# A change to a kernel

A Trainium2 kernel in raw Bass. Each change is traced through the code before it is run; then its result is given, and at the end why.

## The inputs

From the reference program:

~~~python
D_MODEL = 1024
BATCH = 1
SEQ = 1024
DEPTH = 1
CHUNK = 64
NORM_EPS = 1e-6
HG_HEADS = 4
HG_DK = 128
HG_DV = 128
HG_KEY = HG_HEADS * HG_DK
HG_VAL = HG_HEADS * HG_DV
GLA_HEADS = 4
GLA_DK = 64
GLA_DV = 128
GLA_KEY = GLA_HEADS * GLA_DK
GLA_VAL = GLA_HEADS * GLA_DV
GLA_RANK = 16
GLA_TAU = 16.0
ML_HEADS = 4
ML_DK = 64
ML_DV = 128
ML_KEY = ML_HEADS * ML_DK
ML_VAL = ML_HEADS * ML_DV
CONV_K = 4
D_MIX = HG_VAL + GLA_VAL + ML_VAL
SEGMENTS = (
    ("hg_q", HG_KEY), ("hg_f", HG_KEY), ("hg_i", HG_VAL), ("hg_z", HG_VAL),
    ("gla_q", GLA_KEY), ("gla_k", GLA_KEY), ("gla_v", GLA_VAL), ("gla_a", GLA_RANK), ("gla_z", GLA_VAL),
    ("ml_q", ML_KEY), ("ml_k", ML_KEY), ("ml_v", ML_VAL), ("ml_i", ML_HEADS), ("ml_f", ML_HEADS),
    ("ml_o", ML_VAL), ("ml_z", ML_VAL),
)
N_IN = (3 * HG_KEY + HG_VAL) - HG_KEY + HG_VAL + (2 * GLA_KEY + 2 * GLA_VAL + GLA_RANK) + (2 * ML_KEY + 3 * ML_VAL + 2 * ML_HEADS)
_first_inputs = first_inputs
RET_HEADS = 4
def setup_inputs(seed=0):
    out = dict(first_inputs(seed))
    for name, value in second_inputs(seed + 1).items():
        if name != "x":
            out[name + "_2"] = value
    for name, value in third_inputs(seed + 2).items():
        if name != "x":
            out[name + "_3"] = value
    return out
def setup_inputs(seed=0):
    import zlib
    import numpy as np
    out = dict(_drawn_inputs(seed))
    spreads = {}
    factors = {}
    for name, (base, spread) in spreads.items():
        noise = np.random.default_rng([zlib.crc32(name.encode()), seed]).standard_normal(out[name].shape)
        drawn = base * np.exp(spread * noise) if base else spread * noise
        out[name] = jnp.asarray(drawn.astype(out[name].dtype))
    for name, factor in factors.items():
        out[name] = (out[name] * factor).astype(out[name].dtype)
    return out
~~~

## The kernel

This version passes the check below. Parts that the changes do not touch are left out, as marked.

~~~python
from contextlib import ExitStack
import numpy as np
import concourse.bass as bass
from concourse import mybir
from concourse.alu_op_type import AluOpType as ALU
ACT = mybir.ActivationFunctionType
F32 = mybir.dt.float32
F32R = mybir.dt.float32r
U32 = mybir.dt.uint32
P = 128
T = 1024
D = 1024
KD = D // P
C = 128
NCH = T // C
# ... lines 16 to 19 left out
    at, out = 0, {}
# ... lines 21 to 24 left out
class Chain:
    def __init__(self, eng, sem, base=0):
        self.eng, self.sem, self.base, self.k = eng, sem, base, 0
    def __call__(self, ins):
        self.k += 1
        ins.then_inc(self.sem, 1)
        self.eng.wait_ge(self.sem, self.base + self.k)
    def ends(self, per):
        assert self.k == per, (self.k, per)
def wait_alone(eng, sem, value, passed):
    eng.wait_ge(sem, value)
    eng.sem_inc(passed, 1)
# ... lines 37 to 40 left out
def flat(ap):
    return ap.rearrange("p a t -> p (a t)")
def chunks(ap, n=NCH):
    return ap.rearrange("p (c t) -> p c t", c=n)
class Stage:
# ... lines 46 to 57 left out
    def sb(self, name, shape, dt=F32):
        return self.ctx.enter_context(self.nc.sbuf_tensor(f"{self.name}_{name}", shape, dt, side=self.side))
    def sem(self, name):
        self.sems.append(self.nc.alloc_semaphore(f"{self.name}_{name}"))
        return self.sems[-1]
# ... lines 63 to 72 left out
def pair(core, n):
    return core.ps[:, n * T:(n + 1) * T]
def project_half(pe, out, w, h, half, m=P, c0=0, nk=KD):
    t = slice(half * 512, half * 512 + 512)
    for k in range(nk):
        ins = pe.matmul(out[0:m, t], w[:, k * P + c0:k * P + c0 + m], h[:, k, t], start=(k == 0), stop=(k == nk - 1))
    return ins
def project_features(pe, out, w, h, m=P, c0=0, nk=KD):
    for half in range(2):
        ins = project_half(pe, out, w, h, half, m, c0, nk)
# ... lines 83 to 86 left out
        ins = pe.matmul(o, h[:, k, c * C:c * C + C], w[:, k * P:k * P + P],
                        start=(k == 0), stop=(k == nk - 1 and bias is None))
    if bias is not None:
        ins = pe.matmul(o, ones[0:1, :], bias, start=False, stop=True)
# ... lines 91 to 93 left out
        ins = project_chunk(pe, out, w, h, c, ones, bias, nk)
# ... lines 95 to 105 left out
    def __init__(self, core, st, name, pair_n, wt, first, places, kinds, ring=2, proj=None, before=0):
        self.proj, self.before = proj, before
        self.core, self.wt, self.first, self.places = core, wt, first, places
# ... lines 109 to 111 left out
        self.stored = [st.sem(f"{name}_stored{s}") for s in range(ring)]
        self.kept = st.sem(name + "_kept")
# ... lines 114 to 120 left out
    def load(self, sp, u):
        fixed = isinstance(u, int)
        for i in range(self.n):
            at = (u * self.n + self.first + i) * P if fixed else sp.snap(u * (self.n * P) + (self.first + i) * P)
            if not fixed or u * self.n + i >= self.ring:
                sp.wait_ge(self.done, u * self.n + (i + 1 - self.ring))
            src = self.wt[at:at + P, :] if fixed else self.wt[bass.ds(at, P), :]
            sp.dma_start(self.w[:, i % self.ring, :], src).then_inc(self.loaded[i % self.ring], 16)
    def multiply(self, pe, u, i, part=0, parts=1):
        s, (layout, _, bias) = i % self.ring, self.kinds[i]
# ... lines 131 to 159 left out
        s, (layout, func, bias) = i % self.ring, self.kinds[i]
# ... lines 161 to 165 left out
        park, first, stride = self.places[i]
        at = u * (stride * P) + first * P
        dst = park[at:at + P, :] if isinstance(u, int) else park[bass.ds(act.snap(at), P), :]
# ... lines 169 to 175 left out
def places(dram, n, first=0):
# ... lines 177 to 182 left out
        loaded = [st.sem(f"x_loaded{s}") for s in range(ring)]
        turned, kept = st.sem("turned"), st.sem("kept")
# ... lines 185 to 208 left out
def rms_norm(core, name, src, gain, dst, eps=NORM_EPS, park=None, halves=None, stream=None, loads=()):
# ... lines 210 to 281 left out
    def __init__(self, st, y, nk, ring, halves=None):
        self.y, self.nk, self.ring = y, nk, ring
        self.y_hi, self.y_lo = halves or [st.sb(n, [P, nk, T], F32R) for n in ("y_hi", "y_lo")]
        self.w = st.sb("w", [P, ring, nk * P])
        self.w_hi, self.w_lo = (st.sb(n, [P, ring, nk * P], F32R) for n in ("w_hi", "w_lo"))
        self.loaded = [st.sem(f"w_loaded{s}") for s in range(ring)]
        self.w_rounded, self.w_cut, self.y_rounded, self.y_cut, self.done, self.passed = (
            st.sem(n) for n in ("w_rounded", "w_cut", "y_rounded", "y_cut", "projected", "cut_passed"))
    def load(self, sp, wt, first, count):
        for s in range(self.ring):
            sp.dma_start(self.w[:, s, :], wt[(first + s) * P:(first + s + 1) * P, :]).then_inc(self.loaded[s], 16)
        with sp.Fori(1, count // self.ring) as i:
            for s in range(self.ring):
                self.load_next(sp, wt, first, i, s)
    def load_next(self, sp, wt, first, i, s):
        at = sp.snap(i * (self.ring * P) + (first + s) * P)
# ... lines 298 to 319 left out
    def round_y(self, act, loaded=None):
        for k in range(self.nk):
            if loaded is not None:
                act.wait_ge(loaded[k], 16)
            act.activation(self.y_hi[:, k, :], self.y[:, k % self.y.shape[1], :], ACT.Copy).then_inc(self.y_rounded, 1)
    def cut_y(self, eng):
        for k in range(self.nk):
            eng.wait_ge(self.y_rounded, k + 1)
            eng.tensor_tensor(self.y_lo[:, k, :], self.y[:, k % self.y.shape[1], :], self.y_hi[:, k, :], ALU.subtract) \
                .then_inc(self.y_cut, 1)
# ... lines 330 to 348 left out
    def __init__(self, core, st, y, nk, wt, dst, pairs=(0, 1), halves=None):
        self.wt, self.dst, self.out = wt, dst, [pair(core, n) for n in pairs]
        self.proj, self.added = SplitProjection(st, y, nk, 2, halves), st.sem("added")
    def load(self, sp):
        self.proj.load(sp, self.wt, 0, KD)
# ... lines 354 to 374 left out
    RING = 2
    def __init__(self, st, wt, y_hi, y_lo):
        self.wt, self.y_hi, self.y_lo = wt, y_hi, y_lo
        self.w = st.sb("w", [P, self.RING, D])
        self.w_hi, self.w_lo = (st.sb(n, [P, self.RING, D], F32R) for n in ("w_hi", "w_lo"))
        self.loaded = [st.sem(f"w_loaded{s}") for s in range(self.RING)]
        self.rounded, self.cut, self.done, self.passed = (st.sem(n) for n in ("w_rounded", "w_cut", "w_done", "w_passed"))
    def load(self, sp, k, u=0, per=0):
        fixed = isinstance(u, int)
        if not fixed or k >= self.RING:
            sp.wait_ge(self.cut, u * per + (k + 1 - self.RING))
        at = (u * per + k) * P if fixed else sp.snap(u * (per * P) + k * P)
        src = self.wt[at:at + P, :] if fixed else self.wt[bass.ds(at, P), :]
        sp.dma_start(self.w[:, k % self.RING, :], src).then_inc(self.loaded[k % self.RING], 16)
    def cut_tile(self, pool, k, u=0, per=0):
        s = k % self.RING
        w, hi, lo = self.w[:, s, :], self.w_hi[:, s, :], self.w_lo[:, s, :]
        if not isinstance(u, int) or k >= self.RING:
            pool.wait_ge(self.done, u * (4 * per) + 4 * (k + 1 - self.RING))
        wait_alone(pool, self.loaded[s], u * (16 * per // self.RING) + 16 * (k // self.RING + 1), self.passed)
        pool.tensor_copy(hi, w).then_inc(self.rounded, 1)
        pool.wait_ge(self.rounded, u * per + (k + 1))
        pool.tensor_tensor(lo, w, hi, ALU.subtract).then_inc(self.cut, 1)
# ... lines 398 to 406 left out
        y_hi, y_lo = halves
        for half in range(2):
# ... lines 409 to 415 left out
    def multiply_part(self, pe, out, k, part, halves, y_cut=None):
        nk = KD // 2
        for n, (half, ky, t, w, y, start, stop) in enumerate(self.passes(k % self.RING, halves, nk, part)):
# ... lines 419 to 426 left out
        for n, (part, (half, _, t, w, y, start, stop)) in enumerate(todo):
# ... lines 428 to 437 left out
        for n, (half, ky, t, w, y, start, stop) in enumerate(self.passes(k % self.RING, halves or (self.y_hi, self.y_lo))):
# ... lines 439 to 451 left out
    def __init__(self, core, st, stream, pair_n, base, before, kinds, places, ring=2):
        self.core, self.stream, self.out, self.slots = core, stream, pair(core, pair_n), 2 * ring
        self.n, self.first, self.per = len(kinds), base + before, before + len(kinds)
        self.kinds, self.places = kinds, places
        self.sb = st.sb("fill_out", [P, 2 * ring, 512])
        self.kept, self.passed = st.sem("fill_kept"), st.sem("fill_passed")
        self.stored = [st.sem(f"fill_stored{s}") for s in range(self.slots)]
# ... lines 459 to 468 left out
        i, half, s = n // 2, n % 2, n % self.slots
        (func, bias), (park, first, stride) = self.kinds[i], self.places[i]
# ... lines 471 to 475 left out
        at = act.snap(u * (stride * P) + first * P)
# ... lines 477 to 486 left out
        sg, first_other, second_other = (st.sb(n, [P, 2, T]) for n in ("sg", "rw", "sb"))
        loaded = [st.sem("loaded0"), st.sem("loaded1")]
        added, gated, g_ready, joined, back_loaded = (st.sem(n) for n in ("added", "gated", "g_ready", "joined", "back_loaded"))
# ... lines 490 to 530 left out
def out_projection(core, name, y, nk, wt, dst, halves=None):
# ... lines 532 to 554 left out
        stored = [st.sem(f"stored{s}") for s in range(ring)]
# ... lines 556 to 587 left out
        self.shifted, self.exped, self.step = st.sem("lb_shifted"), st.sem("lb_exped"), st.sem("lb_step")
# ... lines 589 to 595 left out
    def finish(self, dve):
        step = Chain(dve, self.step)
        dve.wait_ge(self.exped, 1)
        step(dve.reciprocal(self.one[:, :], self.e[:, :]))
        step(dve.tensor_tensor(self.e[:, :], self.e[:, :], self.one[:, :], ALU.mult))
        step(dve.tensor_tensor(self.lb, self.e[:, :], self.e[:, :], ALU.subtract))
        step(dve.tensor_scalar(self.om, self.lb, -1.0, 1.0, ALU.mult, ALU.add))
class Gates:
    H = 4
    def __init__(self, core, st, stream, w_a2, gl, rows_dram, room, scratch):
        self.core, self.stream, self.w_a2, self.gl, self.rows_dram = core, stream, w_a2, gl, rows_dram
        H = self.H
# ... lines 608 to 616 left out
        self.pre, self.out = pair(core, 0), [pair(core, 0), pair(core, 3)]
    def load(self, sp):
        sp.dma_start(self.wa2[64:80, :], self.w_a2).then_inc(self.a2_loaded, 16)
# ... lines 620 to 630 left out
        core, step = self.core, Chain(act, self.act_step)
# ... lines 632 to 634 left out
        step(act.activation(self.mag, self.mag, ACT.Exp, scale=-1.0))
        act.activation(self.mag, self.mag, ACT.Ln, bias=1.0).then_inc(self.softened, 1)
# ... lines 637 to 641 left out
    def finish(self, act):
        act.wait_ge(self.b_ready, 1)
        act.activation(self.eb, self.b, ACT.Exp)
        act.activation(self.m, self.m, ACT.Exp, scale=-1.0)
        act.activation(self.ke, self.ke, ACT.Exp).then_inc(self.exped, 1)
        act.wait_ge(self.exped, 1)
        for n, r in enumerate((self.b, self.ip, self.ke, self.m, self.eb)):
            act.dma_start(self.rows_dram[n * self.H:(n + 1) * self.H, :], r).then_inc(self.stored, 16)
        act.wait_ge(self.stored, 16 * 5)
    def combine(self, dve, freed):
        core, gl, H = self.core, self.gl, self.H
        step = Chain(dve, self.dve_step)
# ... lines 654 to 678 left out
        last = chunks(self.b)[:, :, C - 1:C].to_broadcast([H, NCH, C])
# ... lines 680 to 685 left out
def hg_branch(core, stream, d, gl, level_mask, fill_kinds, fill_places, parts, y, room):
    units, order = 4, ["f", "q", "v", "z"]
# ... lines 688 to 692 left out
    with Stage(core.nc, "hg") as st:
# ... lines 694 to 704 left out
        A, B = [pair(core, 0), pair(core, 1)], pair(core, 2)
# ... lines 706 to 830 left out
            def exponents(l):
                be, bo = level_views(b[:, :], l)
                ee, eo = level_views(ex[:, l % 2, :], l)
                m = 1 << l
                ref = be[:, :, m - 1:m].to_broadcast([P, T // (2 * m), m])
                dve.tensor_tensor(ee, ref, be, ALU.subtract)
                dve.tensor_tensor(eo, bo, ref, ALU.subtract).then_inc(S["expo_ready"], 1)
            def keep(n, u):
                wait_alone(dve, S["level_done"], u * (LEVELS + 1) + (n + 1), S["passed"])
                src, dst = chunks(A[n % 2]), chunks(att[:, :])
                if n == 0:
                    ins = dve.tensor_tensor(dst, src, per_chunk(core.ident[:, :]), ALU.mult)
                else:
                    ins = dve.copy_predicated(dst, bits(level_mask[:, n - 1, :]), src)
                ins.then_inc(S["att_kept"], 1)
                dve.wait_ge(S["att_kept"], u * (LEVELS + 1) + (n + 1))
# ... lines 847 to 890 left out
def gla_branch(core, stream, base, source, gl, level_mask, fill_kinds, fill_places, parts, y):
# ... lines 892 to 895 left out
    with Stage(core.nc, "gla") as st:
# ... lines 897 to 908 left out
        A, B = [pair(core, 0), pair(core, 1)], pair(core, 2)
# ... lines 910 to 1030 left out
            def exponents(l):
                be, bo = level_views(b[:, :], l)
                ee, eo = level_views(ex[:, l % 2, :], l)
                m = 1 << l
                ref = be[:, :, m - 1:m].to_broadcast([P, T // (2 * m), m])
                dve.tensor_tensor(ee, ref, be, ALU.subtract)
                dve.tensor_tensor(eo, bo, ref, ALU.subtract).then_inc(S["expo_ready"], 1)
# ... lines 1038 to 1132 left out
def mlstm_branch(core, stream, base, source, rows_dram, x_park, y, x, y_ml):
    units, nsub, H = 2, 2, 4
    PARTS = [12, 12, 10, 8, 8, 14]
# ... lines 1136 to 1138 left out
    with Stage(core.nc, "ml") as st:
# ... lines 1140 to 1155 left out
        A, B, F = [pair(core, 0), pair(core, 1)], pair(core, 2), pair(core, 3)
# ... lines 1157 to 1162 left out
            def tile(n):
                return source[n * P:(n + 1) * P, :]
# ... lines 1165 to 1203 left out
            def fill(u, part):
                for n in range(ends[part], ends[part + 1]):
                    i = u * tiles + n // 16
                    stream.multiply(pe, F, base + i, begin=n % 16 * 3, end=n % 16 * 3 + 3, free=(S["added"], 2 * i + 1),
                                    y_cut=S["y_cut"] if i == 0 else None)
# ... lines 1209 to 1447 left out
CW = 31
# ... lines 1449 to 1452 left out
    def tile(name, n):
        s = SEG2[name][0] + n * P
        return s, s + P
# ... lines 1456 to 1543 left out
def retention_branch(core, wt, d, halves):
    order = ["q0", "q1", "k0", "k1", "v0", "v1", "v2", "v3", "g0", "g1", "g2", "g3"]
    nt, units, NV = len(order), RH, RDV // P
    with Stage(core.nc, "ret") as st:
# ... lines 1548 to 1563 left out
        A, B = pair(core, 0), [pair(core, 2), pair(core, 3)]
# ... lines 1565 to 1789 left out
class GatedProjection:
# ... lines 1791 to 1797 left out
    def load(self, sp):
# ... lines 1799 to 1825 left out
    def add(self, dve, i, s, accumulate):
        out, sg = flat(self.dst[:, bass.ds(2 * i + s, 1), :]), self.sg[:, s, :]
# ... lines 1828 to 1867 left out
def conv_norm_and_projection(core, uT, gate, stage, *projection):
    with Stage(core.nc, "cnorm") as st:
        gp = GatedProjection(core, st, stage, *projection)
        mean_done, centred, squared, summed, rooted, scaled, activated, dve_step = (st.sem(n) for n in (
# ... lines 1872 to 1932 left out
def block_2(core, d):
    with Stage(core.nc, "b2") as st:
# ... lines 1935 to 1937 left out
        gate = st.sb("gate", [P, KD, T])
# ... lines 1939 to 1949 left out
SBW, SSH, RWW = 512, 16, 512
# ... lines 1951 to 1955 left out
    def tile(name, n):
        s = SEG3[name][0] + n * P
        return s, min(s + P, SEG3[name][1])
# ... lines 1959 to 1967 left out
def columns_3(i):
    cw, cb, mu = i["conv_w_3"][0], i["conv_b_3"][0], i["rw_mu_3"][0]
# ... lines 1970 to 1979 left out
def lay_out_3(i, d):
    rw, sb, ssd = (in_tiles(i["w_in_3"][0], t) for t in tile_order_3())
    y_rw, y_sb, y_ssd, o = (out_tiles(i[n][0]) for n in ("w_out_rw_3", "w_out_sb_3", "w_out_ssd_3", "w_o_3"))
# ... lines 1983 to 1992 left out
def stick_breaking_branch(core, stream, base, y, sb_park, xz_park, gate_park, y_park):
# ... lines 1994 to 1996 left out
    with Stage(core.nc, "sb") as st:
        q_loaded, k_loaded, v_loaded, y_loaded = (st.sem(n + "_loaded") for n in "qkvy")
# ... lines 1999 to 2001 left out
        neg, soft, keep, later, att = (st.sb(n, [P, 2, T]) for n in ("neg", "soft", "keep", "later", "att"))
# ... lines 2003 to 2016 left out
        def _(sp):
            def load(dst, sem, at):
                src = sb_park[at:at + P, :] if isinstance(at, int) else sb_park[bass.ds(at, P), :]
                sp.dma_start(dst, src).then_inc(sem, 16)
# ... lines 2021 to 2117 left out
        def _(dve):
# ... lines 2119 to 2121 left out
            with dve.Fori(0, units) as u:
# ... lines 2123 to 2152 left out
                yo = flat(y[:, bass.ds(u, 1), :])
                dve.tensor_tensor(yo, yo, O, ALU.mult).then_inc(S["unit_free"], 1)
                step.ends(per)
def ssd_gates(core, stream, base, rows_dram, cols, ct, btok, cb):
    H = SSH
    with Stage(core.nc, "ssdgate") as st:
        pre, bt = st.sb("pre", [P, 2, 3 + T]), st.sb("bt", [P, T])
        raw, mag, dt, cs, ec, de = (st.sb(n, [H, T]) for n in ("raw", "mag", "dt", "cs", "ec", "de"))
# ... lines 2161 to 2167 left out
        def _(sp):
# ... lines 2169 to 2171 left out
            sp.dma_start(rows_dram[0:H, :], cs[:, :]).then_inc(stored, 16)
            sp.dma_start(rows_dram[H:2 * H, :], ec[:, :]).then_inc(stored, 16)
            sp.wait_ge(stored, 32)
# ... lines 2175 to 2179 left out
        def _(pe):
# ... lines 2181 to 2188 left out
            pe.wait_ge(activated, 1)
# ... lines 2190 to 2193 left out
            pe.wait_ge(activated, 2)
# ... lines 2195 to 2201 left out
        def _(act):
            step = Chain(act, act_step)
            act.activation(a_head, core.col("a_log", 0)[0:H, :], ACT.Exp).then_inc(a_ready, 1)
            act.wait_ge(mag_ready, 1)
            step(act.activation(mag[:, :], mag[:, :], ACT.Exp, scale=-1.0))
            act.activation(mag[:, :], mag[:, :], ACT.Ln, bias=1.0).then_inc(softened, 1)
            act.wait_ge(stream.done, 4 * (base + 2))
            act.activation(pre[:, 0, 3:3 + T], pair(core, 0), ACT.Copy).then_inc(evacuated, 1)
            act.wait_ge(cs_ready, 1)
            act.activation(ec[:, :], cs[:, :], ACT.Exp)
            act.activation(de[:, :], de[:, :], ACT.Exp).then_inc(exped, 1)
            act.wait_ge(stream.done, 4 * (base + 3))
            act.activation(pre[:, 1, 3:3 + T], pair(core, 1), ACT.Copy).then_inc(evacuated, 1)
            for n, dst in enumerate((bt, ct)):
                act.wait_ge(conv_done, n + 1)
                act.activation(dst[:, :], dst[:, :], ACT.Silu, bias=core.col("ssd_cb", KD + n)).then_inc(activated, 1)
            act.wait_ge(b_turned, 1)
            act.activation(btok[:, :, :], chunks(pair(core, 2)), ACT.Copy).then_inc(b_kept, 1)
        @block.vector
        def _(dve):
            step = Chain(dve, dve_step)
            dve.wait_ge(stream.done, 4 * (base + 1))
            step(dve.tensor_scalar(raw[:, :], pair(core, 2)[0:H, :], core.col("dt_bias", 0)[0:H, :], None, ALU.add))
            dve.scalar_tensor_tensor(mag[:, :], raw[:, :], -1.0, raw[:, :], ALU.mult, ALU.max).then_inc(mag_ready, 1)
            dve.wait_ge(softened, 1)
            step(dve.scalar_tensor_tensor(dt[:, :], raw[:, :], 0.0, mag[:, :], ALU.max, ALU.add))
            dve.wait_ge(a_ready, 1)
            step(dve.tensor_scalar(raw[:, :], dt[:, :], a_head, -1.0, ALU.mult, ALU.mult))
            for c in range(NCH):
                s = slice(c * C, c * C + C)
                ins = dve.tensor_tensor_scan(cs[:, s], raw[:, s], raw[:, s], 0.0, ALU.add, ALU.bypass)
            step(ins)
            last = chunks(cs[:, :])[:, :, C - 1:C].to_broadcast([H, NCH, C])
            dve.tensor_tensor(chunks(de[:, :]), last, chunks(cs[:, :]), ALU.subtract).then_inc(cs_ready, 1)
            step(dve.memset(pre[:, :, 0:3], 0.0))
            for n, dst in enumerate((bt, ct)):
                dve.wait_ge(evacuated, n + 1)
                step(dve.tensor_scalar(dst[:, :], pre[:, n, 0:T], core.col("ssd_cw0", KD + n), None, ALU.mult))
                for j in range(1, 4):
                    ins = dve.scalar_tensor_tensor(dst[:, :], pre[:, n, j:j + T], core.col(f"ssd_cw{j}", KD + n),
                                                   dst[:, :], ALU.mult, ALU.add)
                    if j < 3:
                        step(ins)
                ins.then_inc(conv_done, 1)
            dve.wait_ge(turned, 1)
            dve.tensor_copy(cols[:, :], pair(core, 3)[:, 0:3 * NCH * H])
            for g in range(2):
                dve.wait_ge(prod_done, g + 1)
# ... lines 2250 to 2256 stand in the diff
        xs = st.sb("xs", [P, 2, T])
        xdt, xend = st.sb("xdt", [P, NCH, P]), st.sb("xend", [P, NCH, P])
# ... lines 2259 to 2502 stand in the diff
                        ins = dve.scalar_tensor_tensor(state[r, c + 1, h], state[r, c, h],
                                                       erep[r, sub, c * C + C - 1:c * C + C],
# ... lines 2505 to 2527 stand in the diff
    r, k, v, kk, b, lw, cum, bonus = (F[:, n, :] for n in range(8))
    NL = LEVELS - 1
    with Stage(core.nc, "rw") as st:
        up, yo = st.sb("up", [P, P]), st.sb("yo", [P, T])[:, :]
        raw = st.sb("raw", [P, 1 + T])
        tok = st.sb("tok", [P, 4, NCH, P])
        at, ak = (st.sb(n, [P, T]) for n in ("at", "ak"))
        ab, ar = (st.sb(n, [P, 2, T]) for n in ("ab", "ar"))
        X, (XT, al1) = raw[:, 1:], (st.sb(n, [P, T]) for n in ("XT", "al1"))
        Y, al, tmp = v, (cum, al1), al1
        WT = st.sb("WT", [P, T])
        sa = U0 = st.sb("U0", [P, NCH, 2, 64])
        M = G = st.sb("M", [P, NCH, 64])
        gc = st.sb("gc", [P, NCH])
        S = {n: st.sem(n) for n in (
            "up_loaded", "y_stored", "evacuated", "unit_free", "raw_free", "mixed", "silu_done", "low_done", "low_kept",
            "kk_raw", "squared", "normed", "rooted", "bonus_in", "bonus_done", "cum_ready", "expd", "factors", "turned", "tok_ready",
            "prods", "prods2", "kept", "level_a", "y_done", "y_kept", "xyx", "x_ready", "w_done", "w_kept",
            "u_done", "u_kept", "sa_done", "sa_ready", "m_done", "m_ready", "out_done", "out_kept",
            "mean_done", "centred", "sq2", "var_done", "rooted2", "dve_step", "passed",
            "lo_raw", "lo_shifted", "lo_mixed", "lo_ready")}
# ... lines 2549 to 2563 left out
        def _(sp):
            def keep_y(u):
                at = sp.snap(u * P)
                sp.dma_start(y_park[bass.ds(at, P), :], yo).then_inc(S["y_stored"], 16)
# ... lines 2568 to 2570 left out
            with sp.Fori(1, units) as u:
                at = sp.snap(u * P)
                sp.wait_ge(S["low_done"], u)
                sp.dma_start(up[:, :], w_up[bass.ds(at, P), :]).then_inc(S["up_loaded"], 16)
# ... lines 2575 to 2579 left out
            sp.dma_start(y_park[(units - 1) * P:units * P, :], yo).then_inc(S["y_stored"], 16)
            sp.wait_ge(S["y_stored"], 16 * units + 16)
        @block.tensor
        def _(pe):
# ... lines 2584 to 2588 left out
            def products(dst, lhs, rhs, sub):
                for c in range(NCH):
                    ins = pe.matmul(dst[:, cs(c)], lhs[rows(sub), cs(c)], rhs[rows(sub), cs(c)], start=True, stop=True)
                return ins
# ... lines 2593 to 2787 left out
        def _(dve):
# ... lines 2789 to 2801 left out
            with dve.Fori(0, units) as u:
# ... lines 2803 to 2827 left out
                last, mid = cc[:, :, C - 1:C], cc[:, :, C // 2 - 1:C // 2]
# ... lines 2829 to 2888 left out
def block_3(core, d):
    nc = core.nc
    with Stage(nc, "b3") as st:
        with Stage(nc, "h3", side="right") as st_h:
# ... lines 2893 to 2911 left out
            cols = s2.sb("cols", [P, 3 * NCH * SSH])
            ct, btok, cb = s2.sb("ct", [P, T]), s2.sb("btok", [P, NCH, P]), s2.sb("cb", [P, 2, T])
# ... lines 2914 to 2929 left out
    def tile(name, n):
        s = SEG1[name][0] + n * P
        return [(s, s + P, 0)]
# ... lines 2933 to 2967 left out
def pack_columns(i):
    index, parts, at = {}, [], 0
    for name, vec in columns(i):
        n = -(-vec.size // P)
        col = np.zeros(n * P, np.float32)
# ... lines 2973 to 3050 left out
~~~

## The check

Each version is built for the chip and then run in the instruction-level simulator with its race detector on. The run must end, and the outputs must be finite and agree with the reference within bounds. A version can fail by a data race, a semaphore race, a deadlock, NaN or inf, wrong values, a read of memory that it has not written, or a refusal by the build. The simulator fills memory that was never written with NaN and refuses most reads of bytes that still belong to an earlier tile.

## Change 1, to the kernel above

~~~diff
--- before.py
+++ after.py
@@ -2250,7 +2250,7 @@
                 dve.tensor_tensor(chunks(cb[:, g, :]), chunks(pair(core, g)),
                                   per_chunk(core.tri[:, :]), ALU.mult)
 def ssd_branch(core, stream, base, xz_park, rows_dram, cols, ct, btok, cb, y, y_park, gate_park, out_park):
-    units, per_group, H = 8, 4, SSH
+    units, H = 8, SSH
     colv = cols[:, :].rearrange("p (n c h) -> p n c h", n=3, c=NCH)
     with Stage(core.nc, "ssd") as st:
         pre = st.sb("pre", [P, 2, 3 + T])
@@ -2259,244 +2259,226 @@
         crep, erep, cdec = (st.sb(n, [P, 2, T]) for n in ("crep", "erep", "cdec"))
         att = st.sb("att", [P, 2, 2, T])
         state = st.sb("state", [P, NCH, P])
-        S = {n: st.sem(n) for n in (
-            "unit_done", "out_free", "conv_done", "activated", "expo_ready", "expd", "att_ready",
-            "x_turned", "x_ready", "update_done", "state_ready", "out_done", "z_ready", "conv_step", "expo_step", "dve_step")}
+        (pre_set, out_free, conv_done, activated, clamped, expd, att_ready, x_turned, x_ready, update_done, state_ready, out_done,
+         z_ready, unit_done, conv_step, dve_step) = (st.sem(n) for n in (
+             "pre_set", "out_free", "conv_done", "activated", "clamped", "expd", "att_ready", "x_turned", "x_ready", "update_done",
+             "state_ready", "out_done", "z_ready", "unit_done", "conv_step", "dve_step"))
         y_hi, y_lo = (st.sb(n, [P, 4, T], F32R) for n in ("o_hi", "o_lo"))
-        y_rw, y_sb = y[:, 4:8, :], st.sb("y_sb", [P, 4, T])
+        raw = (y[:, 4:8, :], st.sb("y_sb", [P, 4, T]))
         sg, ev = st.sb("sg", [P, 2, T]), st.sb("ev", [P, 2, 512])
         y_loaded = [st.sem("rw_loaded"), st.sem("sb_loaded")]
-        y_rounded, y_cut, kept, gated, stored, passed = (st.sem(n) for n in (
-            "y_rounded", "y_cut", "kept", "gated", "stored", "passed"))
-        passed_act = st.sem("passed_act")
-        g_loaded = [st.sem("g_loaded0"), st.sem("g_loaded1")]
+        y_rounded, y_cut, kept, gated = (st.sem(n) for n in ("y_rounded", "y_cut", "kept", "gated"))
+        g_loaded, stored = ([st.sem(f"{n}{e}") for e in range(2)] for n in ("g_loaded", "stored"))
         c_loaded, e_loaded = st.sem("c_loaded"), st.sem("e_loaded")
-        loaded, z_loaded = [st.sem("loaded0"), st.sem("loaded1")], [st.sem("z_loaded0"), st.sem("z_loaded1")]
+        loaded, z_loaded = ([st.sem(f"{n}{par}") for par in range(2)] for n in ("loaded", "z_loaded"))
         A, F, X, U = (pair(core, n) for n in range(4))
-        def g_rows(g):
+        heads = [slice(sub * 64, sub * 64 + 64) for sub in range(2)]
+        def g_rows(u):
+            g = u // 4
             return slice(g * 64, g * 64 + 64)
-        def in_pairs(eng, unit, between=None):
-            for g in range(2):
-                if g and between is not None:
-                    between()
-                with eng.Fori(g * per_group // 2, (g + 1) * per_group // 2 - g) as two:
-                    for par in range(2):
-                        unit(g, two, par)
-            for par in range(2):
-                unit(1, units // 2 - 1, par, last=par == 1)
         block = st.block()
         @block.sync
         def _(sp):
-            def tile(n):
-                return xz_park[n * P:(n + 1) * P, :] if isinstance(n, int) else xz_park[bass.ds(sp.snap(n * P), P), :]
-            def load_pre(u, par):
-                src = tile(u * 2)
-                if not isinstance(u, int):
-                    sp.wait_ge(S["conv_done"], u - 1)
-                sp.dma_start(pre[:, par, 3:], src).then_inc(loaded[par], 16)
-            def load_z(u, par):
-                dst = y[:, u, :] if isinstance(u, int) else flat(y[:, bass.ds(u, 1), :])
-                src = tile(u * 2 + 1)
-                if not isinstance(u, int):
-                    sp.wait_ge(S["z_ready"], u - 1)
-                sp.dma_start(dst, src).then_inc(z_loaded[par], 16)
-            def load_rows(u, n, dst, sem, used, count):
-                def row(r):
-                    return rows_dram[r:r + 1, :] if isinstance(r, int) else rows_dram[bass.ds(sp.snap(r), 1), :]
-                src = [row(u * 2 + (n * H + sub)).to_broadcast([P, T]) for sub in range(2)]
-                if not isinstance(u, int) or u:
-                    sp.wait_ge(used, u * count)
+            def load_pre(u):
+                if u >= 2:
+                    sp.wait_ge(conv_done, u - 1)
+                sp.dma_start(pre[:, u % 2, 3:], xz_park[2 * u * P:(2 * u + 1) * P, :]).then_inc(loaded[u % 2], 16)
+            def load_z(u):
+                if u >= 4:
+                    sp.wait_ge(y_cut, 4)
+                if u >= 2:
+                    sp.wait_ge(z_ready, u - 1)
+                sp.dma_start(y[:, u, :], xz_park[(2 * u + 1) * P:(2 * u + 2) * P, :]).then_inc(z_loaded[u % 2], 16)
+            def load_rows(u, n, dst, sem):
                 for sub in range(2):
-                    sp.dma_start(dst[:, sub, :], src[sub]).then_inc(sem, 16)
+                    r = n * H + u * 2 + sub
+                    sp.dma_start(dst[:, sub, :], rows_dram[r:r + 1, :].to_broadcast([P, T])).then_inc(sem, 16)
             def load_c(u):
-                load_rows(u, 0, crep, c_loaded, S["expo_ready"], 2)
+                if u:
+                    sp.wait_ge(clamped, 2 * u)
+                load_rows(u, 0, crep, c_loaded)
             def load_e(u):
-                load_rows(u, 1, erep, e_loaded, S["state_ready"], 1)
-            def load_gates(u):
-                for e in range(2):
-                    at = (u * 2 + e) * P
-                    src = gate_park[at:at + P, :] if isinstance(u, int) else gate_park[bass.ds(sp.snap(u * (2 * P) + e * P), P), :]
-                    sp.dma_start(sg[:, e, :], src).then_inc(g_loaded[e], 16)
-            def store_parts(u):
-                for e in range(2):
-                    at = (u * 2 + e) * P
-                    dst = out_park[at:at + P, :] if isinstance(u, int) else out_park[bass.ds(sp.snap(u * (2 * P) + e * P), P), :]
-                    sp.wait_ge(gated, u * 4 + (2 * e + 4))
-                    sp.dma_start(dst, sg[:, e, :]).then_inc(stored, 16)
-            load_pre(0, 0)
+                if u:
+                    sp.wait_ge(state_ready, u)
+                load_rows(u, 1, erep, e_loaded)
+            def load_gates(u, e):
+                if u:
+                    sp.wait_ge(stored[e], 16 * u)
+                at = (u * 2 + e) * P
+                sp.dma_start(sg[:, e, :], gate_park[at:at + P, :]).then_inc(g_loaded[e], 16)
+            def store_part(u, e):
+                at = (u * 2 + e) * P
+                sp.wait_ge(gated, 4 * u + 2 * e + 4)
+                sp.dma_start(out_park[at:at + P, :], sg[:, e, :]).then_inc(stored[e], 16)
+            load_pre(0)
             load_c(0)
-            load_pre(1, 1)
+            for k in range(4):
+                sp.dma_start(raw[0][:, k, :], y_park[k * P:(k + 1) * P, :]).then_inc(y_loaded[0], 16)
             load_e(0)
+            load_pre(1)
+            load_c(1)
+            for e in range(2):
+                load_gates(0, e)
+            for u in range(2):
+                load_z(u)
+            stream.load(sp, base + stream.RING)
             for k in range(4):
-                sp.dma_start(y_rw[:, k, :], y_park[k * P:(k + 1) * P, :]).then_inc(y_loaded[0], 16)
-            load_c(1)
-            load_gates(0)
-            for u in range(2):
-                load_z(u, u)
-            for k in range(4):
-                sp.dma_start(y_sb[:, k, :], y_park[(4 + k) * P:(5 + k) * P, :]).then_inc(y_loaded[1], 16)
-            stream.load(sp, base + stream.RING)
-            with sp.Fori(0, units // 2 - 1) as two:
-                for par in range(2):
-                    u = two * 2 + (par + 1)
-                    load_pre(u + 1, par)
-                    load_e(u)
-                    load_c(u + 1)
-                    sp.wait_ge(y_cut, 4)
-                    load_z(u + 1, par)
-                    store_parts(u - 1)
-                    sp.wait_ge(stored, u * 32)
-                    load_gates(u)
-                    stream.load(sp, base + stream.RING + 1 + par, two, 2)
-            load_e(units - 1)
-            store_parts(units - 2)
-            sp.wait_ge(stored, (units - 1) * 32)
-            load_gates(units - 1)
-            stream.load(sp, base + stream.RING + units - 1)
-            store_parts(units - 1)
-            sp.wait_ge(stored, units * 32)
+                sp.dma_start(raw[1][:, k, :], y_park[(4 + k) * P:(5 + k) * P, :]).then_inc(y_loaded[1], 16)
+            for u in range(units):
+                if u + 2 < units:
+                    load_c(u + 2)
+                    load_z(u + 2)
+                if u + 1 < units:
+                    load_e(u + 1)
+                store_part(u, 0)
+                if u + 2 < units:
+                    load_pre(u + 2)
+                if u + 1 < units:
+                    stream.load(sp, base + stream.RING + 1 + u)
+                    load_gates(u + 1, 0)
+                store_part(u, 1)
+                if u + 1 < units:
+                    load_gates(u + 1, 1)
+            for e in range(2):
+                sp.wait_ge(stored[e], 16 * units)
         @block.gpsimd
         def _(pool):
-            def cut_y(first):
-                for k in range(4):
-                    pool.wait_ge(y_rounded, first + k + 1)
-                    pool.tensor_tensor(y_lo[:, k, :], (y_sb if first else y_rw)[:, k, :], y_hi[:, k, :], ALU.subtract) \
-                        .then_inc(y_cut, 1)
-            def unit(two, par):
-                stream.cut_tile(pool, base + stream.RING - 1 + par, two, 2)
-                for e in range(2):
-                    for half in range(2):
-                        n = 4 * par + 2 * e + half
-                        t = slice(half * 512, half * 512 + 512)
-                        pool.wait_ge(kept, two * 8 + (n + 3))
-                        wait_alone(pool, g_loaded[e], two * 32 + (16 * par + 16), passed)
-                        pool.tensor_tensor(sg[:, e, t], sg[:, e, t], ev[:, half, :], ALU.mult).then_inc(gated, 1)
-            for g in range(2):
-                cut_y(4 * g)
-                with pool.Fori(2 * g, 2 * g + 2) as two:
-                    for par in range(2):
-                        unit(two, par)
+            for u in range(units):
+                if u % 4 == 0:
+                    for k in range(3):
+                        pool.wait_ge(y_rounded, u + k + 1)
+                        pool.tensor_tensor(y_lo[:, k, :], raw[u // 4][:, k, :], y_hi[:, k, :], ALU.subtract).then_inc(y_cut, 1)
+                stream.cut_tile(pool, base + stream.RING - 1 + u)
         @block.tensor
         def _(pe):
-            def turn(u, par):
-                pe.wait_ge(S["activated"], u + 1)
+            def turn(u):
+                pe.wait_ge(activated, u + 1)
                 for c in range(NCH):
                     s = slice(c * C, c * C + C)
-                    ins = pe.transpose(X[:, s], xs[:, par, s], core.ident[:, :])
-                ins.then_inc(S["x_turned"], 1)
-            def fill(two, par, begin, end):
-                stream.multiply_two(pe, F, base + par, two, 2, begin, end, (y_hi, y_lo), (kept, two * 8 + (4 * par + 1)))
-            def unit(g, two, par, last=False):
-                u = two * 2 + par
-                pe.wait_ge(S["x_ready"], u + 1)
+                    ins = pe.transpose(X[:, s], xs[:, u % 2, s], core.ident[:, :])
+                ins.then_inc(x_turned, 1)
+            def fill(u, begin, end):
+                if u % 4 == 0 and begin == 0 and end:
+                    pe.wait_ge(y_cut, u + 4)
+                stream.multiply_two(pe, F, base + u, 0, 0, begin, end, (y_hi, y_lo), (kept, 4 * u + 1))
+            def update(u):
+                pe.wait_ge(x_ready, u + 1)
+                g = u // 4
                 for c in range(NCH - 1):
-                    ins = pe.matmul(U[g_rows(g), c * P:c * P + P], btok[:, c, g * 64:g * 64 + 64], xend[:, c, :],
+                    ins = pe.matmul(U[g_rows(u), c * P:c * P + P], btok[:, c, g * 64:g * 64 + 64], xend[:, c, :],
                                     start=True, stop=True)
-                ins.then_inc(S["update_done"], 1)
-                if par == 0:
-                    pe.wait_ge(y_cut, 4 * g + 4)
-                fill(two, par, 0, 18)
-                pe.wait_ge(S["state_ready"], u + 1)
-                pe.wait_ge(S["att_ready"], u * 2 + 2)
-                pe.wait_ge(S["out_free"], u + 1)
-                for sub in range(2):
-                    h = slice(sub * 64, sub * 64 + 64)
+                ins.then_inc(update_done, 1)
+            def products(u):
+                r = g_rows(u)
+                pe.wait_ge(state_ready, u + 1)
+                pe.wait_ge(att_ready, u * 2 + 2)
+                pe.wait_ge(out_free, u + 1)
+                for sub, h in enumerate(heads):
                     for c in range(NCH):
                         s = slice(c * C, c * C + C)
-                        ins = pe.matmul(A[h, s], xdt[:, c, h], att[:, par, sub, s], start=True, stop=(c == 0))
+                        ins = pe.matmul(A[h, s], xdt[:, c, h], att[:, u % 2, sub, s], start=True, stop=(c == 0))
                         if c:
-                            ins = pe.matmul(A[h, s], state[g_rows(g), c, h], cdec[g_rows(g), sub, s],
-                                            start=False, stop=True)
-                ins.then_inc(S["out_done"], 1)
-                fill(two, par, 18, 33)
-                if not last:
-                    turn(u + 1, 1 - par)
-                fill(two, par, 33, 48)
-            turn(0, 0)
-            in_pairs(pe, unit)
+                            ins = pe.matmul(A[h, s], state[r, c, h], cdec[r, sub, s], start=False, stop=True)
+                ins.then_inc(out_done, 1)
+            turn(0)
+            for u in range(units):
+                first = 0 if u == 0 else 16
+                fill(u, 0, first)
+                update(u)
+                fill(u, first, 48)
+                products(u)
+                if u + 1 < units:
+                    turn(u + 1)
         @block.scalar
         def _(act):
-            def silu(u, par):
-                act.wait_ge(S["conv_done"], u + 1)
-                x = xs[:, par, :]
-                act.activation(x, x, ACT.Silu, bias=core.col_at("ssd_cb", u)).then_inc(S["activated"], 1)
-            def decays(u, par):
+            def silu(u):
+                act.wait_ge(conv_done, u + 1)
+                x = xs[:, u % 2, :]
+                act.activation(x, x, ACT.Silu, bias=core.col("ssd_cb", u)).then_inc(activated, 1)
+            def clamp(u, sub):
+                act.wait_ge(c_loaded, 32 * u + 32)
+                if u >= 2:
+                    act.wait_ge(out_done, u - 1)
+                for c in range(NCH):
+                    s = slice(c * C, c * C + C)
+                    ins = act.activation(att[:, u % 2, sub, s], crep[:, sub, s], ACT.Relu, scale=-1.0,
+                                         bias=colv[:, 0, c, u * 2 + sub:u * 2 + sub + 1])
+                ins.then_inc(clamped, 1)
+            def decays(u):
+                act.wait_ge(clamped, 2 * u + 2)
                 for sub in range(2):
-                    act.wait_ge(S["expo_ready"], u * 2 + (sub + 1))
-                    a = att[:, par, sub, :]
-                    act.activation(a, a, ACT.Exp).then_inc(S["expd"], 1)
-            def round_y(first):
+                    a = att[:, u % 2, sub, :]
+                    act.activation(a, a, ACT.Exp, scale=-1.0).then_inc(expd, 1)
+            def round_y(b):
+                act.wait_ge(y_loaded[b], 64)
                 for k in range(4):
-                    act.wait_ge(y_loaded[first // 4], 64)
-                    act.activation(y_hi[:, k, :], (y_sb if first else y_rw)[:, k, :], ACT.Copy).then_inc(y_rounded, 1)
-            def keep(two, par, n):
+                    act.activation(y_hi[:, k, :], raw[b][:, k, :], ACT.Copy).then_inc(y_rounded, 1)
+            def keep(u, n):
                 half = n % 2
-                act.wait_ge(gated, two * 8 + (4 * par + n + 1))
-                wait_alone(act, stream.done, two * 8 + (4 * (base + par) + n + 1), passed_act)
+                act.wait_ge(gated, 4 * u + n + 1)
+                act.wait_ge(stream.done, 4 * (base + u) + n + 1)
                 act.activation(ev[:, half, :], F[:, half * 512:half * 512 + 512], ACT.Copy).then_inc(kept, 1)
-            def unit(g, two, par, last=False):
-                u = two * 2 + par
-                keep(two, par, 0)
-                if not last:
-                    silu(u + 1, 1 - par)
-                keep(two, par, 1)
-                act.wait_ge(z_loaded[par], two * 16 + 16)
-                z = flat(y[:, bass.ds(u, 1), :])
-                act.activation(z, z, ACT.Silu).then_inc(S["z_ready"], 1)
-                if not last:
-                    decays(u + 1, 1 - par)
-                keep(two, par, 2)
-                keep(two, par, 3)
             act.sem_inc(kept, 2)
             act.sem_inc(gated, 2)
-            silu(0, 0)
-            decays(0, 0)
+            for sub in range(2):
+                clamp(0, sub)
+            decays(0)
+            silu(0)
             round_y(0)
-            in_pairs(act, unit, between=lambda: round_y(4))
+            for u in range(units):
+                if u + 1 < units:
+                    clamp(u + 1, 0)
+                keep(u, 0)
+                if u + 1 < units:
+                    clamp(u + 1, 1)
+                    decays(u + 1)
+                keep(u, 1)
+                act.wait_ge(z_loaded[u % 2], 16 * (u // 2) + 16)
+                act.activation(y[:, u, :], y[:, u, :], ACT.Silu).then_inc(z_ready, 1)
+                keep(u, 2)
+                keep(u, 3)
+                if u == 3:
+                    round_y(1)
+                if u + 1 < units:
+                    silu(u + 1)
         @block.vector
         def _(dve):
-            per = 1 + 1 + (NCH - 3) + 1
-            def convolve(u, par, load):
-                x = xs[:, par, :]
-                step = Chain(dve, S["conv_step"], u * 3)
-                dve.wait_ge(loaded[par], load * 16 + 16)
-                step(dve.tensor_scalar(x, pre[:, par, 0:T], core.col_at("ssd_cw0", u), None, ALU.mult))
+            step = Chain(dve, dve_step)
+            def convolve(u):
+                x, taps = xs[:, u % 2, :], Chain(dve, conv_step, 3 * u)
+                dve.wait_ge(loaded[u % 2], 16 * (u // 2) + 16)
+                if u >= 2:
+                    dve.wait_ge(unit_done, u - 1)
+                taps(dve.tensor_scalar(x, pre[:, u % 2, 0:T], core.col("ssd_cw0", u), None, ALU.mult))
                 for j in range(1, 4):
-                    ins = dve.scalar_tensor_tensor(x, pre[:, par, j:j + T], core.col_at(f"ssd_cw{j}", u), x,
-                                                   ALU.mult, ALU.add)
+                    ins = dve.scalar_tensor_tensor(x, pre[:, u % 2, j:j + T], core.col(f"ssd_cw{j}", u), x, ALU.mult, ALU.add)
                     if j < 3:
-                        step(ins)
-                ins.then_inc(S["conv_done"], 1)
-            def spread(u, n, h, width):
-                return colv[:, n, :, bass.ds(u * 2 + h, 1)].to_broadcast([P, NCH, width])
-            def exponents(u, par):
-                dve.wait_ge(c_loaded, u * 32 + 32)
+                        taps(ins)
+                ins.then_inc(conv_done, 1)
+            def mask(u):
                 for sub in range(2):
-                    a = chunks(att[:, par, sub, :])
-                    dve.tensor_tensor(a, chunks(crep[:, sub, :]), spread(u, 0, sub, C), ALU.subtract).then_inc(S["expo_step"], 1)
-                for sub in range(2):
-                    a = chunks(att[:, par, sub, :])
-                    dve.wait_ge(S["expo_step"], u * 2 + (sub + 1))
-                    dve.tensor_scalar(a, a, 0.0, None, ALU.min).then_inc(S["expo_ready"], 1)
-            def unit(g, two, par, last=False):
-                u, r = two * 2 + par, g_rows(g)
-                step = Chain(dve, S["dve_step"], u * per)
-                heads = [slice(sub * 64, sub * 64 + 64) for sub in range(2)]
-                dve.wait_ge(S["x_turned"], u + 1)
+                    dve.wait_ge(expd, u * 2 + (sub + 1))
+                    a = att[:, u % 2, sub, :]
+                    dve.tensor_tensor(a, a, cb[:, u // 4, :], ALU.mult).then_inc(att_ready, 1)
+            def spread(u, n, sub, width):
+                return colv[:, n, :, u * 2 + sub:u * 2 + sub + 1].to_broadcast([P, NCH, width])
+            def take_x(u):
+                dve.wait_ge(x_turned, u + 1)
                 for sub, h in enumerate(heads):
                     ins = dve.tensor_tensor(xdt[:, :, h], chunks(X)[:, :, h], spread(u, 1, sub, 64), ALU.mult)
                 step(ins)
                 for sub, h in enumerate(heads):
                     ins = dve.tensor_tensor(xend[:, :, h], xdt[:, :, h], spread(u, 2, sub, 64), ALU.mult)
-                ins.then_inc(S["x_ready"], 1)
+                ins.then_inc(x_ready, 1)
+            def take_out(u):
+                x = xs[:, u % 2, :]
+                dve.scalar_tensor_tensor(x, x, core.col("d_skip", u), A, ALU.mult, ALU.add).then_inc(out_free, 1)
+            def advance_state(u):
+                r = g_rows(u)
                 dve.wait_ge(e_loaded, u * 32 + 32)
                 for sub in range(2):
                     dve.tensor_tensor(cdec[r, sub, :], ct[r, :], erep[r, sub, :], ALU.mult)
-                for sub in range(2):
-                    dve.wait_ge(S["expd"], u * 2 + (sub + 1))
-                    a = att[:, par, sub, :]
-                    dve.tensor_tensor(a, a, cb[:, g, :], ALU.mult).then_inc(S["att_ready"], 1)
-                dve.wait_ge(S["update_done"], u + 1)
+                dve.wait_ge(update_done, u + 1)
                 step(dve.tensor_copy(state[r, 1, :], U[r, 0:P]))
                 for c in range(1, NCH - 1):
                     for sub, h in enumerate(heads):
@@ -2505,23 +2487,49 @@
                                                        U[r, c * P + sub * 64:c * P + sub * 64 + 64], ALU.mult, ALU.add)
                     if c < NCH - 2:
                         step(ins)
-                ins.then_inc(S["state_ready"], 1)
-                if not last:
-                    convolve(u + 1, 1 - par, two + par)
-                    exponents(u + 1, 1 - par)
-                dve.wait_ge(S["out_done"], u + 1)
-                step(dve.scalar_tensor_tensor(xs[:, par, :], xs[:, par, :], core.col_at("d_skip", u), A, ALU.mult, ALU.add))
-                dve.sem_inc(S["out_free"], 1)
-                dve.wait_ge(S["z_ready"], u + 1)
-                yo = flat(y[:, bass.ds(u, 1), :])
-                dve.tensor_tensor(yo, yo, xs[:, par, :], ALU.mult).then_inc(S["unit_done"], 1)
-                dve.wait_ge(S["unit_done"], u + 1)
-                step.ends(per)
-            dve.memset(pre[:, :, 0:3], 0.0).then_inc(S["out_free"], 1)
-            dve.wait_ge(S["out_free"], 1)
-            convolve(0, 0, 0)
-            exponents(0, 0)
-            in_pairs(dve, unit)
+                ins.then_inc(state_ready, 1)
+            def gate(u, n):
+                e, half = n // 2, n % 2
+                t = slice(half * 512, half * 512 + 512)
+                dve.wait_ge(kept, 4 * u + n + 3)
+                dve.wait_ge(g_loaded[e], 16 * u + 16)
+                dve.tensor_tensor(sg[:, e, t], sg[:, e, t], ev[:, half, :], ALU.mult).then_inc(gated, 1)
+            def finish(u):
+                dve.wait_ge(z_ready, u + 1)
+                dve.wait_ge(out_free, u + 2)
+                dve.tensor_tensor(y[:, u, :], y[:, u, :], xs[:, u % 2, :], ALU.mult).then_inc(unit_done, 1)
+            def cut_last(b):
+                dve.wait_ge(y_rounded, 4 * b + 4)
+                dve.tensor_tensor(y_lo[:, 3, :], raw[b][:, 3, :], y_hi[:, 3, :], ALU.subtract).then_inc(y_cut, 1)
+            dve.memset(pre[:, :, 0:3], 0.0).then_inc(pre_set, 1)
+            dve.sem_inc(out_free, 1)
+            dve.wait_ge(pre_set, 1)
+            convolve(0)
+            mask(0)
+            for u in range(units):
+                if u:
+                    dve.wait_ge(out_done, u)
+                take_x(u)
+                if u:
+                    take_out(u - 1)
+                advance_state(u)
+                if u == 0:
+                    cut_last(0)
+                gate(u, 0)
+                gate(u, 1)
+                if u:
+                    finish(u - 1)
+                if u + 1 < units:
+                    convolve(u + 1)
+                gate(u, 2)
+                gate(u, 3)
+                if u + 1 < units:
+                    mask(u + 1)
+                if u == 3:
+                    cut_last(1)
+            dve.wait_ge(out_done, units)
+            take_out(units - 1)
+            finish(units - 1)
 def rwkv_branch(core, stream, w_up, lo, F, y_park, gate_park, sb_park):
     order = ["r", "k", "v", "g"]
     nt, units = 4, 4
~~~

### Trace

1. The diff, in order.
- Header: `per_group` is dropped and `units` stays 8.
- Semaphores: the names are rebuilt. `clamped` and `pre_set` are new. `stored` becomes two. `passed`, `passed_act`, `expo_ready` and `expo_step` go.
- Views: `raw` holds the two y views, `y[:, 4:8, :]` and `y_sb`.
- SP: loops are unrolled and loads and stores are reordered.
- GpSimd: it cuts k = 0..2 of each y half and the weight tiles. The gating leaves it.
- PE: the order becomes fill, update, fill, products, turn.
- ACT: `clamp` computes the exponents into `att`, and `decays` uses `scale=-1.0`.
- DVE: it gains `gate` and `cut_last`, loses `exponents`, and delays take_out and finish by one unit.

2. Are the new exponents equal to the old? Old: `min(crep - col, 0)`, then Exp. New: `Relu` with `scale=-1.0` and bias col gives max(col - crep, 0), then Exp with scale -1. These are the same value. The bias `colv[:, 0, c, h:h+1]` is a [P,1] operand in SBUF, and the Trainium skill's ScalarE page has ACTIVATE computing func(scale*in+bias) with such operands. `cols` was filled in an earlier stage. The values agree.

3. Is `att` free when it is clamped? For u >= 2, `act.wait_ge(out_done, u - 1)`: u=2 needs products(0), which read `att[:, 0]`; u=7 needs products(5). Exp waits `clamped >= 2u+2`. `mask` waits `expd`, and PE waits `att_ready` at 2u+2. The eight chunk writes carry one increment on the last; the skill's PSUM page calls the ScalarE queue strict FIFO, and the DVE scan loop in `ssd_gates` likewise marks only its last instruction. Closed.

4. `crep` and `erep`: load_c(u) waits `clamped >= 2u`, so clamp(u-1, both subs) has read. The reader waits 32u+32, meaning both DMAs, and the next pair cannot be in flight earlier. load_e(u) waits `state_ready >= u`, after advance_state(u-1). Closed.

5. `pre` and `xs`: load_pre(2) waits conv_done 1 and load_pre(7) waits 6, the conv of unit 5. convolve(2) overwrites `xs[:, 0]` after unit_done 1, and finish(0) precedes it in DVE's u=1 trip. take_out(u-1) follows `out_done >= u`; finish waits out_free u+2 by its own argument: for finish(0) that is 2, one initial plus one take_out. `taps` makes three increments per unit, matching base 3u. The halo memset precedes through `pre_set`. Consistent.

6. `xdt`, `xend`, `cdec`, `state`: DVE's trip u starts with `out_done >= u`, so products(u-1) and the earlier update(u-1) have read them. X is rewritten by turn(u+1) after products(u), which waited state_ready u+1, later than take_x(u). A is rewritten by products(u) after `out_free >= u+1`, take_out(u-1). U is rewritten by update(u) after x_ready u+1, later than advance_state(u-1). No PSUM bank of these meets two engines unordered.

7. The gating ring. Let m = 4u+n, with both counters starting at 2. keep waits `gated >= m+1`, so m-1 gates are done, which includes gate m-2 on the same `ev` half. gate waits `kept >= m+3`, so m+1 keeps are done. store_part(u,e) waits 4u+2e+4, the first 2e+2 gates of unit u. load_gates(u,e) waits stored[e] 16u, and the reader waits g_loaded[e] 16u+16. Each step has its count. `multiply_two` gets base count 4u+1, equal to the old `two*8+4*par+1`; its body is left out.

8. The split cut: `y_cut` now rises from GpSimd (three) and DVE (one). Can `wait_ge(y_cut, 4)` pass without DVE's share? A fourth GpSimd increment needs y_rounded 5, from round_y(1) after keep(3,3), which needs stream.done of unit 3, and those fills follow PE's own wait for 4. So the first four must be the intended four. At u=4 PE waits 8. No other subset reaches it.

9. Are `y_hi` and `y_lo` overwritten while unit 3 reads? round_y(1) follows keep(3,3), which waits `stream.done >= 4*(base+3)+4`. Both second cuts wait on y_rounded. load_z(4) into `raw[0]` memory waits y_cut 4, so ACT's rounding and both cutters have read. That suspicion closes.

10. Deadlock, trip u=0. DVE does convolve(0) and mask(0); ACT does clamp, decays, silu(0), round_y(0). PE turns. `fill(0, 0, 0)` skips its y_cut wait by `and end`; what its empty call does is in left-out lines, and an empty range should issue nothing. update(0) needs x_ready from take_x(0), advance_state(0) follows, then cut_last(0) gives y_cut 4, then fill(0,0,48) starts. Had fill come before update, DVE would never reach cut_last; the `first = 0` line avoids this.

11. Middle trip u=3 to 4. fill(3) parts 2 and 3 need keep(3,0) and keep(3,1), which need gates through (2,3), made in the previous DVE trip. keep(3,2) needs gate(3,0), after update(3), which PE issues after position 16. keep(3,3) needs gate(3,1). Then round_y(1), silu(4) after convolve(4), which precedes gate(3,2). DVE's cut_last(1) ends trip 3, and PE waits y_cut 8 at fill(4,0,16). No cycle.

12. SP trip u: load_c(u+2) waits clamp(u+1,1), after keep(u,0), which needs only loads already issued. load_z(u+2) needs z(u), load_e(u+1) needs state_ready u+1, and store_part(u,1) needs gate(u,3), whose pre(u+1) was loaded a trip earlier. Weights: tile base+3+u loads in trip u, and fill u uses base+u. GpSimd's cut_tile u cuts base+1+u, and its wait is for tile base+u-1 done. The last load is base+9, as in the old code. In order throughout.

13. The tail: `out_done >= 8`, take_out(7), finish(7), and SP waits both stored at 128. finish(7) is not waited on, but `ssd_gates` also ends on an unmarked `cb` write, so the stage's end carries that order. Buffers do not grow.

14. Weighing: no fault is found. The riskiest access is z into `y[:, 4:8]` while the split cut reads it, closed by `sp.wait_ge(y_cut, 4)` with step 8. Residual risk lies in the left-out `multiply_two` and in the two-engine semaphore. The forecast is a pass.

Verdict before the run: it passes the check (chance of passing: 82 in 100).

### Result

The version passed the check. It also gave the right result on a Trainium2 chip.

## Why change 1 passed

A near version produced NaN or inf:

~~~text
NonfiniteError: dt.float32@ssd_crep_set+1024:[[2048, 128], [1, 128]]_acted has 341 nonfinite elements, 2.081298828125%
~~~

From that version to this one (the hunks that bear on the fault; 3 others are left out):

~~~diff
--- before.py
+++ after.py
@@ -2245,6 +2245,5 @@
                 ins.then_inc(conv_done, 1)
             dve.wait_ge(turned, 1)
-            dve.tensor_scalar(cols[:, 0:NCH * H], pair(core, 3)[:, 0:NCH * H], -1.0, None, ALU.mult)
-            dve.tensor_copy(cols[:, NCH * H:], pair(core, 3)[:, NCH * H:3 * NCH * H])
+            dve.tensor_copy(cols[:, :], pair(core, 3)[:, 0:3 * NCH * H])
             for g in range(2):
                 dve.wait_ge(prod_done, g + 1)
@@ -2297,5 +2296,5 @@
             def load_c(u):
                 if u:
-                    sp.wait_ge(expd, 2 * u)
+                    sp.wait_ge(clamped, 2 * u)
                 load_rows(u, 0, crep, c_loaded)
             def load_e(u):
@@ -2397,5 +2396,5 @@
                 x = xs[:, u % 2, :]
                 act.activation(x, x, ACT.Silu, bias=core.col("ssd_cb", u)).then_inc(activated, 1)
-            def decays(u, sub):
+            def clamp(u, sub):
                 act.wait_ge(c_loaded, 32 * u + 32)
                 if u >= 2:
@@ -2403,7 +2402,12 @@
                 for c in range(NCH):
                     s = slice(c * C, c * C + C)
-                    ins = act.activation(att[:, u % 2, sub, s], crep[:, sub, s], ACT.Exp,
+                    ins = act.activation(att[:, u % 2, sub, s], crep[:, sub, s], ACT.Relu, scale=-1.0,
                                          bias=colv[:, 0, c, u * 2 + sub:u * 2 + sub + 1])
-                ins.then_inc(expd, 1)
+                ins.then_inc(clamped, 1)
+            def decays(u):
+                act.wait_ge(clamped, 2 * u + 2)
+                for sub in range(2):
+                    a = att[:, u % 2, sub, :]
+                    act.activation(a, a, ACT.Exp, scale=-1.0).then_inc(expd, 1)
             def round_y(b):
                 act.wait_ge(y_loaded[b], 64)
@@ -2418,13 +2422,15 @@
             act.sem_inc(gated, 2)
             for sub in range(2):
-                decays(0, sub)
+                clamp(0, sub)
+            decays(0)
             silu(0)
             round_y(0)
             for u in range(units):
                 if u + 1 < units:
-                    decays(u + 1, 0)
+                    clamp(u + 1, 0)
                 keep(u, 0)
                 if u + 1 < units:
-                    decays(u + 1, 1)
+                    clamp(u + 1, 1)
+                    decays(u + 1)
                 keep(u, 1)
                 act.wait_ge(z_loaded[u % 2], 16 * (u // 2) + 16)
~~~

The easiest place to break was the decay product. `att` needs the exponential of `crep` minus a column; the near run shows that this difference, unclamped, can exceed what fp32 Exp holds.

The passing code clamps first. `ACT.Relu` with `scale=-1.0` and the `colv` bias gives max(col - crep, 0), so `ACT.Exp, scale=-1.0` sees only arguments at or below 0 and cannot exceed 1.

The near version copied the first columns of `cols` with factor -1.0. It ran `ACT.Exp` on `crep` plus that bias, with no clamp before the exponential. The message names an `acted` value over a 128 by 128 `crep` block with 341 nonfinite elements; 341 of 16384 is 2.0813%. The activation that reads `crep` in that version is the `ACT.Exp` in `decays`, so its own result is what was flagged.

The deciding rule comes from the check, which lists NaN or inf among the failures; the message shows it applied to an intermediate value. The Trainium skill (ScalarE) gives func(scale*in + bias).

The added pass needs its own order: `decays` waits `clamped` at 2u+2, and `load_c` waits `clamped` at 2u before refilling `crep`.

The trace in hindsight. The forecast was right. Step 2 decided it: it derived max(col - crep, 0) followed by Exp with scale -1, equal to the old clamp. It did not go on to say that this bounds Exp at 1, and step 14 named the z load as riskiest instead.

Recounted without error: `out_done` 1 and 6 in step 3, the ring counts in step 7, `y_rounded` 5 in step 8, tile `base+9` in step 12, 128 in step 13. 

Steps 10 and 11 rested on the left-out body of `multiply_two`, and step 13 on an unseen stage end. The pass settles the empty fill and the two-engine `y_cut` for the simulator; the chip run gave a right result.

To carry over. When an exponent's clamp moves to another engine or to the other side of Exp, check that the clamp still precedes Exp, since an unclamped Exp can leave a nonfinite intermediate, which this check rejects.
